# A change to a kernel

A Trainium2 kernel in Tile. Each change is traced through the code before it is run; then its result is given, and at the end why.

## The inputs

From the reference program:

~~~python
D_MODEL = 1024
BATCH = 1
SEQ = 512
DEPTH = 1
F32 = jnp.float32
EPS = 1e-6
MEM_LEN = 256
GRID_W = 64
CONV_W = 3
ML_HEADS = 4
ML_HEAD_DIM = 128
ML_WIDTH = ML_HEADS * ML_HEAD_DIM
ML_CHUNK = 64
NA_HEADS = 8
NA_HEAD_DIM = 64
NA_WIDTH = NA_HEADS * NA_HEAD_DIM
NA_WIN_ROWS_MAX = 8
NA_WIN_COLS = 16
XA_HEADS = 4
XA_HEAD_DIM = 128
XA_WIDTH = XA_HEADS * XA_HEAD_DIM
N_BRANCHES = 3
D_FF = 2816
IN_SPLITS = (ML_WIDTH, ML_WIDTH, ML_WIDTH, ML_WIDTH, 4 * ML_HEADS, 3 * NA_WIDTH, XA_WIDTH, N_BRANCHES * D_MODEL)
IN_WIDTH = sum(IN_SPLITS)
NEG_INIT = -1e30
kernel_name = "hybrid_mlstm_natten_memxattn_block"
_drawn_inputs = setup_inputs
def setup_inputs(seed: int = 0) -> dict:
    key = jax.random.key(seed)
    ks = jax.random.split(key, 24)
    def dense(k, shape, fan_in):
        return jax.random.normal(k, shape, F32) * (fan_in ** -0.5)
    def gain(k, shape):
        return 1.0 + 0.05 * jax.random.normal(k, shape, F32)
    def small(k, shape, scale):
        return scale * jax.random.normal(k, shape, F32)
    L = DEPTH
    return {
        "x": jax.random.normal(ks[0], (BATCH, SEQ, D_MODEL), F32),
        "mem": jax.random.normal(ks[1], (BATCH, MEM_LEN, D_MODEL), F32),
        "mix_norm_g": gain(ks[2], (L, D_MODEL)),
        "w_in": dense(ks[3], (L, D_MODEL, IN_WIDTH), D_MODEL),
        "b_ml_igate": small(ks[4], (L, 2, ML_HEADS), 0.1),
        "b_ml_fgate": jnp.linspace(3.0, 6.0, ML_HEADS, dtype=F32) + small(ks[5], (L, 2, ML_HEADS), 0.1),
        "w_ml_conv": dense(ks[6], (L, CONV_W, 2 * ML_WIDTH), CONV_W),
        "b_ml_conv": small(ks[7], (L, 2 * ML_WIDTH), 0.02),
        "ml_norm_g": gain(ks[8], (L, ML_WIDTH)),
        "na_rpb": small(ks[9], (L, NA_HEADS, 2 * NA_WIN_ROWS_MAX - 1, 2 * NA_WIN_COLS - 1), 0.1),
        "mem_norm_g": gain(ks[10], (L, D_MODEL)),
        "w_mem_kv": dense(ks[11], (L, D_MODEL, 2 * XA_WIDTH), D_MODEL),
        "b_merge_gate": small(ks[12], (L, N_BRANCHES * D_MODEL), 0.02),
        "w_br_ml": dense(ks[13], (L, ML_WIDTH, D_MODEL), ML_WIDTH),
        "w_br_na": dense(ks[14], (L, NA_WIDTH, D_MODEL), NA_WIDTH),
        "w_br_xa": dense(ks[15], (L, XA_WIDTH, D_MODEL), XA_WIDTH),
        "w_out": dense(ks[16], (L, D_MODEL, D_MODEL), D_MODEL),
        "ffn_norm_g": gain(ks[17], (L, D_MODEL)),
        "w_ffn_up": dense(ks[18], (L, D_MODEL, 2 * D_FF), D_MODEL),
        "w_ffn_conv": dense(ks[19], (L, CONV_W, D_FF), CONV_W),
        "b_ffn_conv": small(ks[20], (L, D_FF), 0.02),
        "w_ffn_down": dense(ks[21], (L, D_FF, D_MODEL), D_FF),
        "final_norm_g": gain(ks[22], (D_MODEL,)),
    }
def setup_inputs(seed=0):
    import zlib
    import numpy as np
    out = dict(_drawn_inputs(seed))
    spreads = {}
    factors = {'b_ml_igate': 36.913,
     'b_ml_conv': 8.0,
     'ml_norm_g': 14.486,
     'na_rpb': 26.037,
     'mem_norm_g': 8.0,
     'b_merge_gate': 8.0,
     'b_ffn_conv': 16.286,
     'ffn_norm_g': 4.592}
    for name, (base, spread) in spreads.items():
        noise = np.random.default_rng([zlib.crc32(name.encode()), seed]).standard_normal(out[name].shape)
        drawn = base * np.exp(spread * noise) if base else spread * noise
        out[name] = __import__('jax').numpy.asarray(drawn.astype(out[name].dtype))
    for name, factor in factors.items():
        out[name] = (out[name] * factor).astype(out[name].dtype)
    return out
~~~

## The kernel

This version passes the check below. Parts that the changes do not touch are left out, as marked.

~~~python
import math
from contextlib import ExitStack
import numpy as np
import concourse.bass as bass
import concourse.tile as tile
from concourse import mybir
from concourse.masks import make_identity
from concourse._compat import with_exitstack
F32 = mybir.dt.float32
F32R = mybir.dt.float32r
AF = mybir.ActivationFunctionType
ALU = mybir.AluOpType
AX = mybir.AxisListType
P = 128
S = 512
D = 1024
KT = D // P
NT = S // P
M = 256
DFF = 2816
FT = DFF // P
HF = FT // 2
HB = (HF + 1) // 2
Hf = S // 2
NU = 15
WARM = 14
RM, RB = 0.7, 1.25
RATE = 1.0
EPS = 1e-6
NEG = -1e30
BW = 1088
GAP = 16
HI256 = 48
HWD, HWT = 544, 576
UNIT = 2112
ROWS, GW = 8, 64
CW = (0, 8, 24, 32)
C_ML = (128.0 ** -0.5) / 4.0
XSC = 128.0 ** -0.5
GK = math.sqrt(2.0 / math.pi) * 0.044715
GC = 1.0 / 0.044715
TMC, TMK = (272, 512, 256), (4, 2, 4)
CUTS = ((0, 128, 256, 512, 1024), (0, 1024))
VEC = {}
# ... lines 45 to 49 left out
NVEC = _o
PRODUCTS = (("B11", "T3"), ("B21", "T2", "T1", "T4", "B22"))
QUARTERS = ("B11", "B12", "B21", "B22")
def block_list():
    L = []
    for i in range(4):
        L.append((("mlq", i), 1024))
    for f in range(4):
        L.append((("mlk", f), 1024))
    for c in range(3):
        for h in range(8 // TMK[c]):
            L.append((("tm", c, h), TMK[c] * TMC[c]))
    for n in ("xaq", "o", "memk", "memv", "naq", "nak"):
        for f in range(4):
            L.append(((n, f), 1024))
    for br in range(3):
        for fp in range(4):
            for f in (2 * fp, 2 * fp + 1) if br < 2 else range(8 if fp == 0 else 0):
                L.append((("g", br, f), 1024))
            L.append((("br", br, fp), 1024))
    for f in range(8):
        L.append((("out", f), 1024))
    for hh in range(2):
        for f in range(HF * hh, HF * (hh + 1)):
            L.append((("ua", f), 1024))
            L.append((("uu", f), 1024))
        for p in PRODUCTS[hh]:
            for i in range(HB):
                L.append((("dn", p, i), min(2, HF - 2 * i) * 512))
    return L
BLOCKS = block_list()
BINDEX = {}
# ... lines 82 to 88 left out
QSIZE = P * 512 * HF
QOFF = {}
for _n in QUARTERS:
    QOFF[_n] = _off
    _off += QSIZE
WTOTAL = _off
BCOLS = {n: (lambda k: P) for n in ("mlk", "o", "xaq", "memk", "naq", "nak", "g", "out", "ua", "uu")}
BCOLS.update({n: (lambda k: 512) for n in ("mlq", "memv", "dn")})
BCOLS["tm"] = lambda k: TMC[k[1]]
BCOLS["br"] = lambda k: 256
@with_exitstack
def hybrid_block(ctx, tc, xg, xT, memT, wflat, vecs, gbias, nabias, out):
    nc = tc.nc
    V, A, G, PE, SY = nc.vector, nc.scalar, nc.gpsimd, nc.tensor, nc.sync
    cp = ctx.enter_context(tc.tile_pool(name="cp", bufs=1))
    wp = ctx.enter_context(tc.tile_pool(name="wp", bufs=3))
    up = ctx.enter_context(tc.tile_pool(name="up", bufs=NU))
    sp = ctx.enter_context(tc.tile_pool(name="sp", bufs=7))
    tp = ctx.enter_context(tc.tile_pool(name="tp", bufs=2))
    mmp = ctx.enter_context(tc.tile_pool(name="mmp", bufs=4, space=bass.MemoryType.PSUM))
    atp = ctx.enter_context(tc.tile_pool(name="atp", bufs=4, space=bass.MemoryType.PSUM))
    dp = ctx.enter_context(tc.tile_pool(name="dp", bufs=1, space=bass.MemoryType.DRAM))
    uid = [0]
    def nm(s):
        uid[0] += 1
        return f"{s}_{uid[0]}"
    def unit(dt=F32):
        return up.tile([P, UNIT], dt, tag="unit", name=nm("u"))
    def scr(n=512):
        return sp.tile([P, S], F32, tag="scr", name=nm("s"))[:, :n]
    def tiny(n):
        return tp.tile([P, 32], F32, tag="tiny", name=nm("y"), bufs=12)[:, :n]
    def mmps():
        return mmp.tile([P, 512], F32, tag="mm", name=nm("mm"))
    def atps():
        return atp.tile([P, 512], F32, tag="at", name=nm("at"))
    wsum = {n: dp.tile([QSIZE], F32, name=f"wsum_{n}") for n in ("T1", "T2", "T3", "T4")}
    wide = lambda a: a.rearrange("(p n) -> p n", n=1024)
    quarter = lambda n: wsum[n] if n in wsum else wflat[QOFF[n]:QOFF[n] + QSIZE]
    def sum_steps():
        for d, n in (("T1", "B11"), ("T3", "B12")):
            A.dma_start(wide(wsum[d]), wide(quarter(n)))
            yield
        for d, n in (("T1", "B12"), ("T3", "B22")):
            G.dma_start(wide(wsum[d]), wide(quarter(n)), accum_op=ALU.add, max_dma_last_dim=8192)
            yield
        for d, n, m in (("T2", "T1", "B22"), ("T4", "T2", "B21")):
            G.dma_start(wide(wsum[d]), wide(quarter(n)))
            yield
            G.dma_start(wide(wsum[d]), wide(quarter(m)), accum_op=ALU.add, max_dma_last_dim=8192)
            yield
    sums = sum_steps()
    raws, split = {}, {}
    RAW_AHEAD, SPLIT_AHEAD = 3, 1
    st = {"raw": 0, "split": 0}
    def emit_raw(i):
        key, n = BLOCKS[i]
        _, off, _ = BINDEX[key]
        r = wp.tile([P, BW], F32, tag="raw", name=nm("wr"), bufs=3)
        raws[i] = r
        if i < 2:
            return [(r[:, a:b], wflat[off + P * a:off + P * b].rearrange("(p n) -> p n", p=P))
                    for a, b in zip(CUTS[i], CUTS[i][1:])]
        src = wflat
        if key[0] == "dn":
            src, off = (wsum[key[1]], off) if key[1] in wsum else (wflat, QOFF[key[1]] + off)
        SY.dma_start(r[:, :n], src[off:off + P * n].rearrange("(p n) -> p n", p=P))
    def halves(i):
        n, c = BLOCKS[i][1], BCOLS[BLOCKS[i][0][0]](BLOCKS[i][0])
        k = n // c
        k0 = k if n <= HWD else (k + 1) // 2
        return c, [(0, k0)] + ([(k0, k)] if k0 < k else [])
    def emit_split(i):
        key, n = BLOCKS[i]
        r = raws.pop(i)
        c, hs = halves(i)
        split[i] = []
        for a, b in hs:
            m = (b - a) * c
            h = wp.tile([P, HWT], F32R, tag="hi", name=nm("wh"), bufs=4)
            l = wp.tile([P, HWT], F32R, tag="lo", name=nm("wl"), bufs=4)
# ... lines 170 to 178 left out
            for k in range(a, b):
                q = slice((k - a) * c, (k - a + 1) * c)
                split[i].append((h[:, q], l[:, q]))
    def weights(key):
        i, _, n = BINDEX[key]
        while st["raw"] <= min(i + RAW_AHEAD, len(BLOCKS) - 1):
            emit_raw(st["raw"])
            st["raw"] += 1
        while st["split"] <= min(i + SPLIT_AHEAD, len(BLOCKS) - 1):
            emit_split(st["split"])
            st["split"] += 1
        return split.pop(i)
    def mm3(ps, lh, ll, rh, rl, start, stop):
        PE.matmul(ps, lh, rh, start=start, stop=False)
        PE.matmul(ps, lh, rl, start=False, stop=False)
        st["mm"] = PE.matmul(ps, ll, rh, start=False, stop=stop).ins
    def split_act(h, l, src, scale=1.0):
        A.activation(h, src, AF.Copy, scale=scale)
        V.scalar_tensor_tensor(l, src, scale, h.bitcast(F32), op0=ALU.mult, op1=ALU.subtract)
    vec = cp.tile([P, NVEC], F32, name="vec")
    gb = cp.tile([P, 16], F32, name="gbf")
    def vcol(name, i):
        o = VEC[name] + i
        return vec[:, o:o + 1]
    xk = []
    def load_x(k):
        if k < KT:
            t = scr()
            SY.dma_start(t, xT[k])
            xk.append(t)
    one = nc.const_aps.tensor(1.0, [P, 256], mybir.dt.bfloat16)
    pw = atps()
    for _ in range(WARM):
        PE.matmul(pw[:, :256], one[:, :P], one, start=True, stop=True)
    xgt = cp.tile([P, KT + S], F32, name="xgt")
# ... lines 214 to 231 left out
    A.activation(cp.tile([P, 2], F32, name="first"), nc.const_aps.tensor(1.0, [P, 2], F32), AF.Tanh)
    SY.dma_start(vec, vecs)
    cp.tile([P, GAP], F32, name="gap")
    ident = cp.tile([P, P], F32, name="ident")
    make_identity(nc, ident)
    ones = cp.tile([P, P], F32, name="ones")
    G.memset(ones, 1.0)
    onesr = cp.tile([P, P], F32R, name="onesr")
    G.memset(onesr.bitcast(F32), 1.0)
    nhalf = cp.tile([P, 16], F32, name="nhalf")
    G.memset(nhalf, -0.5)
    msk = []
    for d in range(2):
        sgn = 1 if d == 0 else -1
        m = cp.tile([P, P], F32, name=f"msk{d}")
        G.memset(m, 0.0)
        G.affine_select(out=m, in_=m, compare_op=ALU.is_ge, fill=NEG, base=0,
                        pattern=[[sgn, P]], channel_multiplier=-sgn)
        msk.append(m)
    pads = []
    for i in range(2):
        t = cp.tile([P, 514], F32, name=f"pad{i}")
# ... lines 254 to 256 left out
    mgbh = cp.tile([P, 24], F32, name="mgbh")
    V.tensor_scalar(mgbh, vec[:, VEC["mgb"]:VEC["mgb"] + 24], 0.5, None, op0=ALU.mult)
    ngh = cp.tile([P, 4], F32, name="ngh")
    V.tensor_scalar(ngh, vec[:, VEC["mlng"]:VEC["mlng"] + 4], 0.5, None, op0=ALU.mult)
    def two_parts(acc, ntok):
        h, l = [sp.tile([P, S], F32R, tag="scr", name=nm("s"))[:, :ntok] for _ in range(2)]
        A.activation(h, acc, AF.Copy)
        V.tensor_tensor(l, acc, h.bitcast(F32), op=ALU.subtract)
        return h, l
    def square_sums(parts, ntok):
        ps = atps()
        for i in range(2):
            st["mm"] = PE.matmul(ps[:, :ntok], onesr, parts[i], start=i == 0, stop=i == 1).ins
        return ps
    def rstd_cols(ps, ntok, tag, n=D):
        nt = ntok // P
        v, junk = tiny(nt), scr(P)
        for t in range(nt):
            V.tensor_tensor_reduce(junk, ps[:, t * P:(t + 1) * P], ident, 1.0 / n, 0.0, ALU.mult, ALU.add,
                                   accum_out=v[:, t:t + 1])
        col = cp.tile([P, nt], F32, name=f"rc_{tag}")
        st["pool"] = G.tensor_tensor(col, v, nhalf[:, :nt], op=ALU.pow).ins
        return col
    def rstd_wide(ps, ntok, tag, n=D):
        v, y = scr(ntok), scr(ntok)
        rb = cp.tile([P, ntok], F32, name=f"rb_{tag}", tag=f"rb{ntok}", bufs=1)
        A.activation(v, ps[:, :ntok], AF.Ln, scale=1.0 / n)
        A.activation(y, v, AF.Exp, scale=-0.5)
        V.scalar_tensor_tensor(v, ps[:, :ntok], -0.5 / n, y, op0=ALU.mult, op1=ALU.mult)
        V.tensor_tensor(v, v, y, op=ALU.mult)
        V.scalar_tensor_tensor(rb, v, 1.5, y, op0=ALU.add, op1=ALU.mult)
        return rb
    def row_parts(col, ntok):
        nt = ntok // P
        ch, cl = tp.tile([P, 32], F32R, tag="tiny", name=nm("y"), bufs=12)[:, :nt], tiny(nt)
        A.activation(ch, col, AF.Copy)
        V.tensor_tensor(cl, col, ch.bitcast(F32), op=ALU.subtract)
        dgs = []
        for c in (ch.bitcast(F32), cl):
            dg = sp.tile([P, S], F32R, tag="scr", name=nm("s"))[:, :ntok]
            for t in range(nt):
                V.tensor_scalar(dg[:, t * P:(t + 1) * P], ident, c[:, t:t + 1], None, op0=ALU.mult)
            dgs.append(dg)
        return dgs
    def rstd_row(col, ntok, tag):
        dgs = row_parts(col, ntok)
        pb = atps()
        for n, dg in enumerate(dgs):
            PE.matmul(pb[:, :ntok], onesr, dg, start=n == 0, stop=n == 1)
        rb = cp.tile([P, ntok], F32, name=f"rb_{tag}", tag=f"rb{ntok}", bufs=1)
        A.activation(rb, pb[:, :ntok], AF.Copy)
        return rb
    hx = [unit(F32R) for _ in range(4)]
    XH = [hx[k // 4 * 2][:, (k % 4) * S:(k % 4 + 1) * S] for k in range(KT)]
    XL = [hx[k // 4 * 2 + 1][:, (k % 4) * S:(k % 4 + 1) * S] for k in range(KT)]
    acc = cp.tile([P, S], F32, name="acc_x", tag="acc", bufs=1)
# ... lines 313 to 334 left out
    def x_low(h):
        V.scalar_tensor_tensor(XL[0][:, h], xk[0][:, h], xgt[:, 0:1], XH[0][:, h].bitcast(F32), op0=ALU.mult, op1=ALU.subtract)
    def x_square(k):
        if k == 0:
            A.activation(acc, xk[k], AF.Square)
        else:
            sq = scr()
            A.activation(sq, xk[k], AF.Square)
            V.scalar_tensor_tensor(acc, acc, EPS * D / P if k == 1 else 0.0, sq, op0=ALU.add, op1=ALU.add)
    norm = []
    late = []
    def flush():
        while late:
            late.pop(0)()
    def proj(key, XHs, XLs, n=S, at={}, ps=None):
        ws = weights(key)
        k0 = 0 if ps is None else 1
        if ps is None:
            ps = mmps()
        for k in range(k0, KT):
            mm3(ps[:, :n], ws[k][0], ws[k][1], XHs[k], XLs[k], k == 0, k == KT - 1)
            if k == 1:
                flush()
            if k in at:
                at[k]()
        return ps
    x_part(0)
# ... lines 362 to 396 left out
    rcc = cp.tile([P, NT], F32, name="rcc")
    V.tensor_scalar(rcc, rc, C_ML, None, op0=ALU.mult)
    npad = [0]
    def conv(ps, rbt, w, b, i, n):
        pad = pads[npad[0] % 2]
        npad[0] += 1
        V.tensor_tensor(pad[:, 1:513], ps, rbt, op=ALU.mult)
        t1 = scr()
        A.activation(t1, pad[:, 0:512], AF.Identity, scale=vcol(w, i), bias=vcol(b, i))
        V.scalar_tensor_tensor(t1, pad[:, 1:513], vcol(w, n + i), t1, op0=ALU.mult, op1=ALU.add)
        V.scalar_tensor_tensor(t1, pad[:, 2:514], vcol(w, 2 * n + i), t1, op0=ALU.mult, op1=ALU.add)
        return t1
    def silu2(dst, sl, c):
        th = scr()
        A.activation(th, c, AF.Tanh, scale=0.5)
        V.scalar_tensor_tensor(dst[:, sl], th, 1.0, c, op0=ALU.add, op1=ALU.mult)
# ... lines 413 to 419 left out
    MH = [mh_u[:, k * M:(k + 1) * M] for k in range(KT)]
    ML = [ml_u[:, k * M:(k + 1) * M] for k in range(KT)]
    macc = cp.tile([P, M], F32, name="acc_m")
    def mem_part(kp):
        t = scr()
        SY.dma_start(t.rearrange("p (k m) -> p k m", k=2), memT[:, 2 * kp:2 * kp + 2, :])
        sq = scr()
        A.activation(sq, t, AF.Square)
        for i in range(2):
            k = 2 * kp + i
            split_act(MH[k], ML[k], t[:, i * M:(i + 1) * M], vcol("mem_g", k))
            if k == 0:
                V.scalar_tensor_tensor(macc, sq[:, :M], EPS * D / P, sq[:, M:2 * M], op0=ALU.add, op1=ALU.add)
            elif k > 1:
                V.tensor_tensor(macc, macc, sq[:, i * M:(i + 1) * M], op=ALU.add)
    Gt = cp.tile([P, NT, 16], F32, name="Gt")
# ... lines 436 to 438 left out
    nav_d = dp.tile([S, 1024], F32R, name="nav_d")
    for c in range(3):
# ... lines 441 to 450 left out
        for t in range(NT):
# ... lines 452 to 458 left out
            if c > 0:
                nv = sp.tile([P, S], F32R, tag="scr", name=nm("nv"))[:, :512]
# ... lines 461 to 468 left out
    def load_vwin(hp):
        vw = unit(F32R)
        for b in range(4):
            for hf in range(2):
                i = 2 * b + hf
                for r in range(4):
                    G.dma_start(vw[r * 32:(r + 1) * 32, i * 256:(i + 1) * 256],
                                nav_v[hf, r, CW[b]:CW[b] + 32, hp * 256:(hp + 1) * 256])
        return vw
    ml = {}
    def ml_prep():
        gv = Gt.rearrange("p t (d k h) -> p t d k h", d=2, k=2)
        T4 = lambda a: a.rearrange("p (t d h) -> p t d h", t=4, d=2)
# ... lines 482 to 486 left out
        A.activation(e, af, AF.Exp, scale=-1.0)
        r = tiny(32)
        V.tensor_scalar(r, e, 2.0, None, op0=ALU.add)
        V.reciprocal(r, r)
        z = tiny(32)
        V.tensor_tensor(z, e, r, op=ALU.mult)
        z2 = tiny(32)
        V.tensor_tensor(z2, z, z, op=ALU.mult)
# ... lines 495 to 498 left out
        V.scalar_tensor_tensor(p, p, 1.0, z, op0=ALU.add, op1=ALU.mult)
        mn = tiny(32)
        V.tensor_scalar(mn, f, 0.0, None, op0=ALU.min)
        lf = cp.tile([P, 32], F32, name="lf")
        V.scalar_tensor_tensor(lf, p, -2.0, mn, op0=ALU.mult, op1=ALU.add)
        yield
        lfc = cp.tile([P, NT, 100], F32, name="lfc")
# ... lines 506 to 519 left out
        on = tp.tile([P, 2 * M], F32, tag="nab", name=nm("on"))
# ... lines 521 to 525 left out
        cu = tp.tile([P, 2 * M], F32, tag="nab", name=nm("cu"))
# ... lines 527 to 533 left out
        rd = dp.tile([2, 4, S], F32, name="rd")
# ... lines 535 to 545 left out
        em = cp.tile([P, NT, 36], F32, name="em")
        mc = cp.tile([P, NT, 36], F32, name="mc")
        A.activation(mc, pmv[:, :, 0:36], AF.Copy)
        A.activation(em, pmv[:, :, 0:36], AF.Exp, scale=-1.0)
        def spread():
# ... lines 551 to 554 left out
            tot = cp.tile([P, 4, 2, 4], F32, name="tot")
            V.tensor_copy(tot.rearrange("p t d h -> p (t d h)"), pt[:, :32])
            mh = cp.tile([P, 4, 2, 4], F32, name="mh")
            V.tensor_copy(mh.rearrange("p t d h -> p (t d h)"), pt[:, 64:96])
            V.tensor_tensor(tot, tot, mh, op=ALU.subtract)
            bi = cp.tile([P, 2, 4, 4], F32, name="bi")
            wt = cp.tile([P, 2, 4, 4], F32, name="wt")
            dec = cp.tile([P, 2, 2, 4], F32, name="dec")
# ... lines 563 to 569 left out
        ml.update(rd=rd, em=em)
        late.append(spread)
    def ml_all():
        yield from ml_prep()
        rd, em = ml["rd"], ml["em"]
        def load_R(h):
            R, rm = [], []
            for d in range(2):
                t = tp.tile([P, S], F32, tag="R", name=nm("R"), bufs=4)
                SY.dma_start(t, rd[d, h].partition_broadcast(P))
                R.append(t)
                rm.append(tp.tile([P, S], F32, tag="R", name=nm("R"), bufs=4))
            return R, rm
        def mask(R, rm):
            for d in range(2):
                with tc.issue_after(st["dve"]):
                    V.tensor_tensor(rm[d].rearrange("p (j c) -> p j c", j=4), R[d].rearrange("p (j c) -> p j c", j=4),
                                    msk[d].unsqueeze(1).to_broadcast([P, 4, P]), op=ALU.add)
        def keys(h):
# ... lines 589 to 595 left out
            C = u[:, 774:1548].rearrange("p (d c e) -> p d c e", d=2, c=3)
            def weigh():
                wt = ml["wt"]
                for d in range(2):
                    st["dve"] = V.tensor_tensor(wva[:, d], va[:, d:d + 3, h, 0:129],
                                                wt[:, d, d:d + 3, h:h + 1].to_broadcast([P, 3, 129]), op=ALU.mult).ins
# ... lines 602 to 620 left out
        def weights_J(h, J, R, rm):
# ... lines 622 to 626 left out
            E = tp.tile([P, 4, P], F32, tag="E", name=nm("E"))
# ... lines 628 to 637 left out
            return E, ps
        def values_J(h, J, E, ps, C, H, ss):
            js = slice(J * P, (J + 1) * P)
            pv = ps[:, :260].rearrange("p (d c) -> p d c", d=2)
# ... lines 642 to 654 left out
            A.activation(sq, H[:, js], AF.Square, accum_out=ss[:, J:J + 1])
        def normalise(H, ss):
            v = tiny(4)
            V.tensor_scalar(v, ss, 1.0 / 128.0, EPS, op0=ALU.mult, op1=ALU.add)
            rs = tiny(4)
            G.tensor_tensor(rs, v, nhalf[:, :4], op=ALU.pow)
            for J in range(NT):
                js = slice(J * P, (J + 1) * P)
                V.tensor_scalar(H[:, js], H[:, js], rs[:, J:J + 1], None, op0=ALU.mult)
        def emit_y(h, H):
            pt = atps()
            for J in range(NT):
                js = slice(J * P, (J + 1) * P)
                PE.transpose(pt[:, js], H[:, js], ident)
            y = scr()
            V.scalar_tensor_tensor(y, pt, ngh[:, h:h + 1], so[0][:, h * S:(h + 1) * S], op0=ALU.mult, op1=ALU.mult)
            hs = slice(h * S, (h + 1) * S)
            if not yml:
                yml.extend([unit(F32R), unit(F32R)])
            split_act(yml[0][:, hs], yml[1][:, hs], y)
        prev = None
        E = None
# ... lines 677 to 679 left out
        for h in range(4):
# ... lines 681 to 684 left out
            C = st_h[2]
            yield
            H = tp.tile([P, S], F32, tag="H", name=nm("H"), bufs=4)
            ss = tiny(4)
            mask(R, rm)
            E = weights_J(h, 0, R, rm)
            yield
            for J in range(1, NT):
# ... lines 693 to 697 left out
                E = E2
# ... lines 699 to 707 left out
    def na_all(nq, nk, vw0, yh, yl):
        QZ = [[tp.tile([P, S], F32R, tag="H", name=nm("QZ"), bufs=4) for _ in range(2)] for _ in range(2)]
# ... lines 710 to 712 left out
        def prep(hp):
            qn = nq[:, hp * S:(hp + 1) * S]
            kn = nk[:, hp * S:(hp + 1) * S]
            QL = QZ[hp % 2]
            QS, KS = [], []
            for e in range(2):
                own, oth = slice(64 * e, 64 * e + 64), slice(64 - 64 * e, 128 - 64 * e)
                q2 = tp.tile([P, S], F32R, tag="R", name=nm("QS"), bufs=4)
                k2 = tp.tile([P, S], F32R, tag="R", name=nm("KS"), bufs=4)
# ... lines 722 to 729 left out
        def bias_tile(i):
            bt = tp.tile([P, 2 * M], F32, tag="nab", name=nm("nab"))
            SY.dma_start(bt, nabias[i // 2, i % 2])
            return bt
        def scores(i, ops, bt):
            QS, KS, QL = ops
# ... lines 736 to 758 left out
        def transposes(i, sm):
# ... lines 760 to 763 left out
            for bl in range(2):
                w = tp.tile([P, 4, P], F32R, tag="E", name=nm("w")).rearrange("p a b -> p (a b)")
# ... lines 766 to 771 left out
        def values(i, pp, vw):
            e, bp = (i // 2) % 2, i % 2
            py = atps()
            for bl in range(2):
                for hf in range(2):
                    c = (2 * (2 * bp + bl) + hf) * 256 + e * P
                    PE.matmul(py[:, bl * 256:(bl + 1) * 256], vw[:, c:c + P], pp[bl][:, hf * 256:(hf + 1) * 256],
                              start=hf == 0, stop=hf == 1)
            return py
# ... lines 781 to 819 left out
    def xa_all(xq, mk, mv, yh, yl):
        rt = lambda: tp.tile([P, S], F32R, tag="R", name=nm("X"), bufs=4)
        vv = lambda a: a.rearrange("p (m c) -> p m c", m=2)
        def prep(h):
            q, k = (rt(), rt()), rt()
            split_act(q[0], q[1], xq[:, h * S:(h + 1) * S])
            k = (k[:, :M], k[:, M:])
            split_act(k[0], k[1], mk[:, h * M:(h + 1) * M])
            return q, k
        def prep_v(h):
            v = rt()
            v = (v[:, :M], v[:, M:])
            split_act(vv(v[0]), vv(v[1]), vv(mv)[:, :, h * P:(h + 1) * P])
            return v
# ... lines 834 to 852 left out
        def transposes(tq, sm, pT):
            pt = atps()
            for i in range(2):
                for hf in range(2):
                    PE.transpose(pt[:, (2 * hf + i) * P:(2 * hf + i + 1) * P],
                                 sm[:, i * M + hf * P:i * M + (hf + 1) * P], ident)
            for hf in range(2):
                ms = slice(tq * M, (tq + 1) * M)
                split_act(pT[hf][0][:, ms], pT[hf][1][:, ms], pt[:, hf * M:(hf + 1) * M])
        def values(h, v, pT):
            py = atps()
            for hf in range(2):
                vs = slice(hf * P, (hf + 1) * P)
                mm3(py, v[0][:, vs], v[1][:, vs], pT[hf][0], pT[hf][1], hf == 0, hf == 1)
            hs = slice(h * S, (h + 1) * S)
            split_act(yh[:, hs], yl[:, hs], py)
# ... lines 869 to 871 left out
        for h in range(4):
# ... lines 873 to 877 left out
            pT = [[sp.tile([P, S], F32R, tag="scr", name=nm("s"))[:, :S] for _ in range(2)] for _ in range(2)]
# ... lines 879 to 888 left out
    def step(n=1):
        quota[0] += n
        while quota[0] >= 1 and gens:
            try:
                next(gens[0])
                quota[0] -= 1
            except StopIteration:
                gens.pop(0)
        if not gens:
            quota[0] = 0.0
# ... lines 899 to 907 left out
    for f in range(4):
        ps = proj(("o", f), XH, XL)
        t = scr()
        V.tensor_tensor(t, ps, rb, op=ALU.mult)
        A.activation(t, t, AF.Tanh, scale=0.5)
        if f == 0:
            so.append(unit())
            msum = two_parts(macc, M)
        if f == 1:
            with tc.issue_after(st["mm"]):
                mps = square_sums(msum, M)
            mrb, mrc = rstd_wide(mps, M, "m"), rstd_cols(mps, M, "m")
        V.tensor_scalar(so[0][:, f * S:(f + 1) * S], t, 1.0, None, op0=ALU.add)
        if f % 2:
            next(sums)
# ... lines 923 to 925 left out
    for f in range(4):
        ps = proj(("memk", f), MH, ML, M)
        V.tensor_tensor(mk[:, f * M:(f + 1) * M], ps[:, :M], mrb, op=ALU.mult)
        if f == 1:
            next(sums)
        step(RM)
    pss = [mmps() for _ in range(2)]
    for i in range(4):
        if i == 1:
            next(sums)
        ws = weights(("memv", i))
        for t in range(2):
            tsl = slice(t * P, (t + 1) * P)
            for k in range(2):
                kk = 2 * i + k
                mm3(pss[t], MH[kk][:, tsl], ML[kk][:, tsl], ws[k][0], ws[k][1], kk == 0, kk == KT - 1)
        step(RM)
    for t in range(2):
        A.activation(mv[:, t * 512:(t + 1) * 512], pss[t], AF.Copy, scale=mrc[:, t:t + 1])
    nq, nk = unit(), unit()
    rv = lambda a: a.rearrange("p (r b c) -> p b r c", r=ROWS, b=4)
    for f in range(4):
        ps = proj(("naq", f), XH, XL)
        V.tensor_tensor(nq[:, f * S:(f + 1) * S].rearrange("p (b r c) -> p b r c", r=ROWS, b=4), rv(ps), rv(rb),
                        op=ALU.mult)
        if f % 3 == 0:
            next(sums)
        step(RB)
    for f in range(4):
        ps = proj(("nak", f), XH, XL)
        V.scalar_tensor_tensor(nk[:, f * S:(f + 1) * S], ps, 0.125, rb, op0=ALU.mult, op1=ALU.mult)
        if f % 2:
            next(sums)
        step(RB)
    mg = []
    mgv = lambda f: mg[f // 4][:, (f % 4) * S:(f % 4 + 1) * S]
    ys = {0: yml}
    tags = {0: ("ml_all",), 1: ("xa_all",), 2: ("na_all",)}
    def drain(names):
        while any(g.__name__ in names for g in gens):
            step(1)
# ... lines 967 to 975 left out
        def gate(f, t):
            ps = proj(("g", br, f), XH, XL, at={} if br else {3: lambda: step(RATE / 2)})
            V.tensor_tensor(t, ps, rb, op=ALU.mult)
            A.activation(t, t, AF.Tanh, scale=0.5, bias=mgbh[:, gi * 8 + f:gi * 8 + f + 1])
            step(1 if br else RATE / 2)
            return t
# ... lines 982 to 1007 left out
    GH = [mhu[k // 4 * 2][:, (k % 4) * S:(k % 4 + 1) * S] for k in range(KT)]
    GL = [mhu[k // 4 * 2 + 1][:, (k % 4) * S:(k % 4 + 1) * S] for k in range(KT)]
# ... lines 1010 to 1014 left out
    HH = [h2[k // 4 * 2][:, (k % 4) * S:(k % 4 + 1) * S] for k in range(KT)]
    HL = [h2[k // 4 * 2 + 1][:, (k % 4) * S:(k % 4 + 1) * S] for k in range(KT)]
    acc2 = cp.tile([P, S], F32, name="acc_2", tag="acc", bufs=1)
# ... lines 1018 to 1021 left out
        V.tensor_tensor(x2[f], ps, xr, op=ALU.add)
# ... lines 1023 to 1029 left out
    C = [unit(), unit()]
    def cv(t, f):
        o = t % 2 * D + f * S
        return C[t // 2][:, o:o + S]
    def turn(g):
        t, f = g % NT, g // NT
        pt = atps()
        for i in range(4):
            PE.transpose(pt[:, i * P:(i + 1) * P], x2[4 * f + i][:, t * P:(t + 1) * P], ident)
        A.activation(cv(t, f), pt, AF.Copy)
    pieces = [("R", 4), ("H", 4), ("nab", 2), ("E", 1)]
    r0 = [tp.tile([P, S], F32, tag=tag, name=nm("r"), **({} if n < 4 else {"bufs": 4})) for tag, k in pieces for n in [k] for _ in range(k)]
    one_, two_ = slice(0, Hf), slice(Hf, S)
    def parts():
        us = [unit(F32R) for _ in range(3)]
        at = lambda i: us[i // 8][:, i % 8 * Hf:(i % 8 + 1) * Hf]
        return [at(2 * k) for k in range(HF)], [at(2 * k + 1) for k in range(HF)]
    def product(name, ab, banks, first, hold=0, then={}):
        ah, al = ab
        ws = []
        for i in range(HB):
            ws += weights(("dn", name, i))
            if i == 0:
                flush()
            for g in then.get(i, ()):
                g()
            for k in range(2 * i, len(ws)):
                for t in range(2):
                    if k < HF - hold or t == 0:
                        tile_mm(ah[k], al[k], ws[k], banks[t], t, first and k == 0)
        for k in range(HF - hold, HF):
            tile_mm(ah[k], al[k], ws[k], banks[1], 1, first and k == 0)
    def tile_mm(ah, al, w, bank, t, start):
        ts = slice(t * P, (t + 1) * P)
        PE.matmul(bank, ah[:, ts], w[0], start=start, stop=False, skip_group_check=True)
        PE.matmul(bank, ah[:, ts], w[1], start=False, stop=False, skip_group_check=True)
        PE.matmul(bank, al[:, ts], w[0], start=False, stop=True, skip_group_check=True)
    def gather(banks, a, f, op):
        for t in range(2):
            c = cv(2 * a + t, f)
            V.tensor_tensor(c, c, banks[t], op=op)
    ss = [tiny(2) for _ in range(NT)]
    def squares(t, f):
        sq = scr()
        A.activation(sq, cv(t, f), AF.Square, scale=D ** -0.5, accum_out=ss[t][:, f:f + 1])
    def gain(t, f):
        G.tensor_tensor(cv(t, f), cv(t, f), gfin[:, f * S:(f + 1) * S], op=ALU.mult)
    def finish(t):
        col = tiny(1)
        v = tiny(1)
        V.tensor_scalar(v, ss[t][:, 0:1], EPS, ss[t][:, 1:2], op0=ALU.add, op1=ALU.add)
        G.tensor_tensor(col, v, nhalf[:, :1], op=ALU.pow)
        for f in range(2):
            A.activation(cv(t, f), cv(t, f), AF.Copy, scale=col)
        SY.dma_start(out[t * P:(t + 1) * P, :], C[t // 2][:, t % 2 * D:(t % 2 + 1) * D])
    for hh in range(2):
        if hh == 0:
            a11, s3 = parts(), parts()
        else:
            ru = [unit() for _ in range(3)]
            r1 = [ru[j // 4][:, j % 4 * S:(j % 4 + 1) * S] for j in range(HF)]
            a12, s1 = parts(), parts()
        for j in range(HF):
            f = HF * hh + j
            if f == 0:
                wa, wu = weights(("ua", f)), weights(("uu", f))
                pa, pu = mmps(), mmps()
                for k in range(KT):
# ... lines 1098 to 1107 left out
            else:
                pa = pa1 if f == 1 else proj(("ua", f), HH, HL)
                if 2 <= f < 10:
                    turn(f - 2)
            c = conv(pa, rb2, "ffw", "ffb", f, FT)
            sq = scr()
            A.activation(sq, c, AF.Square)
            V.scalar_tensor_tensor(sq, sq, GC, c, op0=ALU.add, op1=ALU.mult)
            A.activation(sq, sq, AF.Tanh, scale=GK)
            V.scalar_tensor_tensor(c, sq, 1.0, c, op0=ALU.add, op1=ALU.mult)
            G.tensor_tensor(c, c, rb2, op=ALU.mult)
            if f > 0:
                pu = pu1 if f == 1 else proj(("uu", f), HH, HL)
            r = (r1 if hh else r0)[j]
            V.tensor_tensor(r, pu, c, op=ALU.mult)
            if hh == 0:
                split_act(a11[0][j], a11[1][j], r[:, one_], 0.5)
                G.tensor_tensor(r[:, one_], r[:, one_], r[:, two_], op=ALU.subtract)
                late.append(lambda j=j, r=r: split_act(s3[0][j], s3[1][j], r[:, one_], 0.5))
            else:
                q = r0[j]
                split_act(a12[0][j], a12[1][j], r[:, one_], 0.5)
                G.tensor_tensor(q[:, two_], q[:, two_], r[:, two_], op=ALU.subtract)
                late.append(lambda j=j, q=q: split_act(s1[0][j], s1[1][j], q[:, two_], 0.5))
                G.tensor_tensor(q[:, one_], q[:, one_], r[:, two_], op=ALU.add)
                G.tensor_tensor(r[:, one_], r[:, one_], q[:, one_], op=ALU.subtract)
        if hh == 0:
            pa_, pd = [atps() for _ in range(2)], [mmps() for _ in range(2)]
            product("B11", a11, pa_, True)
            product("T3", s3, pd, True, then={0: [lambda: gather(pa_, 0, 0, ALU.add)]})
            late.append(lambda b=pd: (gather(b, 1, 0, ALU.add), gather(b, 1, 1, ALU.subtract)))
    pd, pc = [mmps() for _ in range(2)], [atps() for _ in range(2)]
    s2, gfin = parts(), unit()
    SY.dma_start(gfin[:, :D], gbias[16:].partition_broadcast(P))
    def slices(ab, src, cols, scale, i0=0):
        d = {}
        for j in range(HF):
            d.setdefault(min(i0 + j // 2, HB - 1), []).append(lambda j=j: split_act(ab[0][j], ab[1][j], src[j][:, cols], scale))
        return d
    def ready(f, *ts):
        for t in ts:
            squares(t, f)
            gain(t, f)
    def at(d, i, *fs):
        d.setdefault(i, []).extend(fs)
        return d
    product("B21", a12, pd, True, then=slices(s2, r0, one_, -0.5))
    a22 = parts()
    product("T2", s2, pa_, False, then=at(slices(a22, r1, two_, 0.5, 1), 1, lambda: gather(pd, 0, 0, ALU.add),
                                          lambda: ready(0, 0, 1)))
    s4 = parts()
    product("T1", s1, pc, True, then=at(slices(s4, r1, one_, 0.5, 1), 0, lambda: gather(pa_, 0, 1, ALU.subtract),
                                        lambda: gather(pa_, 1, 1, ALU.subtract)))
    product("T4", a22, pa_, False, then={0: [lambda: gather(pc, 1, 1, ALU.add), lambda: ready(1, 2, 3)]})
    product("B22", s4, pc, False, hold=3, then={0: [lambda: gather(pa_, 1, 0, ALU.add), lambda: ready(0, 2, 3),
                                                    lambda: finish(2), lambda: finish(3)]})
    for t in range(2):
        V.tensor_tensor(cv(t, 1), cv(t, 1), pc[t], op=ALU.add)
        if t == 0:
            squares(0, 1)
            gain(0, 1)
            finish(0)
    s0 = tiny(1)
    V.tensor_scalar(s0, ss[1][:, 0:1], EPS, None, op0=ALU.add)
    squares(1, 1)
    col = tiny(1)
    v = tiny(1)
    V.tensor_tensor(v, s0, ss[1][:, 1:2], op=ALU.add)
    G.tensor_tensor(col, v, nhalf[:, :1], op=ALU.pow)
    oa, ob = scr(), scr()
    A.activation(oa[:, :256], cv(1, 0)[:, :256], AF.Copy, scale=col)
    V.tensor_scalar(oa[:, 256:], cv(1, 0)[:, 256:], col, None, op0=ALU.mult)
    SY.dma_start(out[P:2 * P, :512], oa)
    V.scalar_tensor_tensor(ob[:, :256], cv(1, 1)[:, :256], col, gfin[:, S:S + 256], op0=ALU.mult, op1=ALU.mult)
    V.scalar_tensor_tensor(ob[:, 256:], cv(1, 1)[:, 256:], col, gfin[:, S + 256:D], op0=ALU.mult, op1=ALU.mult)
    A.dma_start(out[P:2 * P, 512:], ob)
def _tiles(a):
    return a.reshape(-1, P, a.shape[1]).transpose(1, 0, 2)
# ... lines 1186 to 1200 left out
    for key, n in BLOCKS:
# ... lines 1202 to 1241 left out
    wflat = np.concatenate(parts)
# ... lines 1243 to 1257 left out
        cols = CW[b] + kc
# ... lines 1259 to 1268 left out
def kernel(**inputs):
    import concourse.bacc as _bacc
    from concourse.bass_utils import run_bass_kernel_spmd as _run
    inp = {k: np.asarray(v) for k, v in inputs.items()}
    arrays = {k: np.ascontiguousarray(v) for k, v in _layout(inp).items()}
    nc = _bacc.Bacc("TRN2", target_bir_lowering=False, num_devices=1, dynamic_dma_scratch_size=8192)
    args = {k: nc.dram_tensor(k, v.shape, mybir.dt.from_np(v.dtype), kind="ExternalInput").ap() for k, v in arrays.items()}
    out = nc.dram_tensor("out", (S, D), F32, kind="ExternalOutput").ap()
    with tile.TileContext(nc) as tc:
        hybrid_block(tc, out=out, **args)
    r = _run(nc, [arrays], core_ids=[0])
    return r.results[0]["out"].reshape(1, S, D)
~~~

## The check

Each version is built for the chip and then run in the instruction-level simulator with its race detector on. The run must end, and the outputs must be finite and agree with the reference within bounds. A version can fail by a data race, a semaphore race, a deadlock, NaN or inf, wrong values, a read of memory that it has not written, or a refusal by the build. The simulator fills memory that was never written with NaN and refuses most reads of bytes that still belong to an earlier tile. Tile gives a tile its slot at its first write; tiles of one tag take their slots in the order in which the code first writes them, while other ready work may be reordered; a deadlock over slots is found when the kernel is built.

## Change 1, to the kernel above

~~~diff
--- before.py
+++ after.py
@@ -48,6 +48,7 @@
     VEC[_n] = _o
     _o += _w
 NVEC = _o
+SUMS = {"xaq": 0.5, "o": 0.5, "memk": 0.5, "naq": 0.5, "nak": 0.5, ("g", 0): 0.5, "out": 0.5, "ua": 0.5}
 PRODUCTS = (("B11", "T3"), ("B21", "T2", "T1", "T4", "B22"))
 QUARTERS = ("B11", "B12", "B21", "B22")
 def block_list():
@@ -87,6 +88,7 @@
     BINDEX[_k] = (_i, _off, _n)
     _off += P * _n
 QSIZE = P * 512 * HF
+QCUT = (0, P * 512 * 4, P * 512 * 8, QSIZE)
 QOFF = {}
 for _n in QUARTERS:
     QOFF[_n] = _off
@@ -122,22 +124,32 @@
         return mmp.tile([P, 512], F32, tag="mm", name=nm("mm"))
     def atps():
         return atp.tile([P, 512], F32, tag="at", name=nm("at"))
-    wsum = {n: dp.tile([QSIZE], F32, name=f"wsum_{n}") for n in ("T1", "T2", "T3", "T4")}
+    wsum = {(n, c): dp.tile([QCUT[c + 1] - QCUT[c]], F32, name=f"wsum_{n}_{c}") for n in PRODUCTS[0][1:] + PRODUCTS[1][1:4] for c in range(3)}
     wide = lambda a: a.rearrange("(p n) -> p n", n=1024)
-    quarter = lambda n: wsum[n] if n in wsum else wflat[QOFF[n]:QOFF[n] + QSIZE]
+    def quarter(n, c):
+        return wide(wsum[n, c] if (n, c) in wsum else wflat[QOFF[n] + QCUT[c]:QOFF[n] + QCUT[c + 1]])
     def sum_steps():
-        for d, n in (("T1", "B11"), ("T3", "B12")):
-            A.dma_start(wide(wsum[d]), wide(quarter(n)))
-            yield
-        for d, n in (("T1", "B12"), ("T3", "B22")):
-            G.dma_start(wide(wsum[d]), wide(quarter(n)), accum_op=ALU.add, max_dma_last_dim=8192)
-            yield
-        for d, n, m in (("T2", "T1", "B22"), ("T4", "T2", "B21")):
-            G.dma_start(wide(wsum[d]), wide(quarter(n)))
-            yield
-            G.dma_start(wide(wsum[d]), wide(quarter(m)), accum_op=ALU.add, max_dma_last_dim=8192)
-            yield
+        for d, n, m in (("T3", "B12", "B22"), ("T1", "B11", "B12"), ("T2", "T1", "B22"), ("T4", "T2", "B21")):
+            for i in range(6):
+                after = yield
+                c = i % 3
+                mark = G.tensor_copy(tiny(1), after[:, 0:1].bitcast(F32)).ins
+                with tc.issue_after(mark):
+                    if i < 3:
+                        G.dma_start(quarter(d, c), quarter(n, c))
+                    else:
+                        G.dma_start(quarter(d, c), quarter(m, c), accum_op=ALU.add, max_dma_last_dim=8192)
     sums = sum_steps()
+    next(sums)
+    nsum = [0.0]
+    def sum_step(rate, ws):
+        nsum[0] += rate
+        if nsum[0] >= 1:
+            nsum[0] -= 1
+            try:
+                sums.send(ws[0][1])
+            except StopIteration:
+                pass
     raws, split = {}, {}
     RAW_AHEAD, SPLIT_AHEAD = 3, 1
     st = {"raw": 0, "split": 0}
@@ -151,7 +163,8 @@
                     for a, b in zip(CUTS[i], CUTS[i][1:])]
         src = wflat
         if key[0] == "dn":
-            src, off = (wsum[key[1]], off) if key[1] in wsum else (wflat, QOFF[key[1]] + off)
+            c = key[2] // 2
+            src, off = (wsum[key[1], c], off - QCUT[c]) if (key[1], c) in wsum else (wflat, QOFF[key[1]] + off)
         SY.dma_start(r[:, :n], src[off:off + P * n].rearrange("(p n) -> p n", p=P))
     def halves(i):
         n, c = BLOCKS[i][1], BCOLS[BLOCKS[i][0][0]](BLOCKS[i][0])
@@ -348,6 +361,8 @@
             late.pop(0)()
     def proj(key, XHs, XLs, n=S, at={}, ps=None):
         ws = weights(key)
+        if (key[0], key[1]) in SUMS or key[0] in SUMS:
+            sum_step(SUMS.get(key[0]) or SUMS[key[:2]], ws)
         k0 = 0 if ps is None else 1
         if ps is None:
             ps = mmps()
@@ -918,21 +933,15 @@
                 mps = square_sums(msum, M)
             mrb, mrc = rstd_wide(mps, M, "m"), rstd_cols(mps, M, "m")
         V.tensor_scalar(so[0][:, f * S:(f + 1) * S], t, 1.0, None, op0=ALU.add)
-        if f % 2:
-            next(sums)
         step(RB)
     mkv = unit()
     mk, mv = mkv[:, 0:1024], mkv[:, 1024:2048]
     for f in range(4):
         ps = proj(("memk", f), MH, ML, M)
         V.tensor_tensor(mk[:, f * M:(f + 1) * M], ps[:, :M], mrb, op=ALU.mult)
-        if f == 1:
-            next(sums)
         step(RM)
     pss = [mmps() for _ in range(2)]
     for i in range(4):
-        if i == 1:
-            next(sums)
         ws = weights(("memv", i))
         for t in range(2):
             tsl = slice(t * P, (t + 1) * P)
@@ -948,14 +957,10 @@
         ps = proj(("naq", f), XH, XL)
         V.tensor_tensor(nq[:, f * S:(f + 1) * S].rearrange("p (b r c) -> p b r c", r=ROWS, b=4), rv(ps), rv(rb),
                         op=ALU.mult)
-        if f % 3 == 0:
-            next(sums)
         step(RB)
     for f in range(4):
         ps = proj(("nak", f), XH, XL)
         V.scalar_tensor_tensor(nk[:, f * S:(f + 1) * S], ps, 0.125, rb, op0=ALU.mult, op1=ALU.mult)
-        if f % 2:
-            next(sums)
         step(RB)
     mg = []
     mgv = lambda f: mg[f // 4][:, (f % 4) * S:(f % 4 + 1) * S]
@@ -1068,20 +1073,42 @@
         for t in range(2):
             c = cv(2 * a + t, f)
             V.tensor_tensor(c, c, banks[t], op=op)
-    ss = [tiny(2) for _ in range(NT)]
-    def squares(t, f):
+    sv = cp.tile([P, 3 * NT], F32, name="sv")
+    ss = [sv[:, 2 * t:2 * t + 2] for t in range(NT)]
+    def squares(src, t, f):
         sq = scr()
-        A.activation(sq, cv(t, f), AF.Square, scale=D ** -0.5, accum_out=ss[t][:, f:f + 1])
+        A.activation(sq, src, AF.Square, scale=D ** -0.5, accum_out=ss[t][:, f:f + 1])
     def gain(t, f):
         G.tensor_tensor(cv(t, f), cv(t, f), gfin[:, f * S:(f + 1) * S], op=ALU.mult)
-    def finish(t):
+    def ready(f, *ts):
+        for t in ts:
+            squares(cv(t, f), t, f)
+            gain(t, f)
+    def early(t, f):
+        v = sv[:, 2 * NT + t:2 * NT + t + 1]
+        V.tensor_scalar(v, ss[t][:, f:f + 1], EPS, None, op0=ALU.add)
+        return v
+    def power(t, v, f):
         col = tiny(1)
-        v = tiny(1)
-        V.tensor_scalar(v, ss[t][:, 0:1], EPS, ss[t][:, 1:2], op0=ALU.add, op1=ALU.add)
-        G.tensor_tensor(col, v, nhalf[:, :1], op=ALU.pow)
-        for f in range(2):
-            A.activation(cv(t, f), cv(t, f), AF.Copy, scale=col)
+        V.tensor_tensor(col, ss[t][:, f:f + 1], v, op=ALU.add)
+        G.tensor_tensor(col, col, nhalf[:, :1], op=ALU.pow)
+        return col
+    def finish(t, v):
+        col = power(t, v, 0)
+        A.activation(cv(t, 0), cv(t, 0), AF.Copy, scale=col)
+        V.tensor_scalar(cv(t, 1), cv(t, 1), col, None, op0=ALU.mult)
         SY.dma_start(out[t * P:(t + 1) * P, :], C[t // 2][:, t % 2 * D:(t % 2 + 1) * D])
+    def split_half(ab, j, src, eng=V):
+        A.activation(ab[0][j], src, AF.Copy)
+        eng.tensor_tensor(ab[1][j], src, ab[0][j].bitcast(F32), op=ALU.subtract)
+    def slices(ab, src, cols, i0, eng=V):
+        d = {}
+        for j in range(HF):
+            d.setdefault(min(i0 + j // 2, HB - 1), []).append(lambda j=j: split_half(ab, j, src[j][:, cols], eng))
+        return d
+    def also(d, i, *fs):
+        d.setdefault(i, []).extend(fs)
+        return d
     for hh in range(2):
         if hh == 0:
             a11, s3 = parts(), parts()
@@ -1115,72 +1142,61 @@
             V.scalar_tensor_tensor(sq, sq, GC, c, op0=ALU.add, op1=ALU.mult)
             A.activation(sq, sq, AF.Tanh, scale=GK)
             V.scalar_tensor_tensor(c, sq, 1.0, c, op0=ALU.add, op1=ALU.mult)
-            G.tensor_tensor(c, c, rb2, op=ALU.mult)
+            (V if j == HF - 1 else G).tensor_tensor(c, c, rb2, op=ALU.mult)
             if f > 0:
                 pu = pu1 if f == 1 else proj(("uu", f), HH, HL)
-            r = (r1 if hh else r0)[j]
-            V.tensor_tensor(r, pu, c, op=ALU.mult)
-            if hh == 0:
-                split_act(a11[0][j], a11[1][j], r[:, one_], 0.5)
-                G.tensor_tensor(r[:, one_], r[:, one_], r[:, two_], op=ALU.subtract)
-                late.append(lambda j=j, r=r: split_act(s3[0][j], s3[1][j], r[:, one_], 0.5))
-            else:
-                q = r0[j]
-                split_act(a12[0][j], a12[1][j], r[:, one_], 0.5)
-                G.tensor_tensor(q[:, two_], q[:, two_], r[:, two_], op=ALU.subtract)
-                late.append(lambda j=j, q=q: split_act(s1[0][j], s1[1][j], q[:, two_], 0.5))
-                G.tensor_tensor(q[:, one_], q[:, one_], r[:, two_], op=ALU.add)
-                G.tensor_tensor(r[:, one_], r[:, one_], q[:, one_], op=ALU.subtract)
+            def gated(j=j, pu=pu, c=c):
+                r, q = (r1 if hh else r0)[j], r0[j]
+                V.scalar_tensor_tensor(r, pu, 0.5, c, op0=ALU.mult, op1=ALU.mult)
+                if hh == 0:
+                    split_half(a11, j, r[:, one_])
+                    G.tensor_tensor(r[:, one_], r[:, two_], r[:, one_], op=ALU.subtract)
+                    late.append(lambda: split_half(s3, j, r[:, one_]))
+                else:
+                    split_half(a12, j, r[:, one_])
+                    G.tensor_tensor(q[:, two_], q[:, two_], r[:, two_], op=ALU.subtract)
+                    late.append(lambda: split_half(s1, j, q[:, two_]))
+                    G.tensor_tensor(q[:, one_], q[:, one_], r[:, two_], op=ALU.subtract)
+                    G.tensor_tensor(r[:, one_], r[:, one_], q[:, one_], op=ALU.add)
+            if j < HF - 1:
+                gated()
         if hh == 0:
             pa_, pd = [atps() for _ in range(2)], [mmps() for _ in range(2)]
-            product("B11", a11, pa_, True)
-            product("T3", s3, pd, True, then={0: [lambda: gather(pa_, 0, 0, ALU.add)]})
-            late.append(lambda b=pd: (gather(b, 1, 0, ALU.add), gather(b, 1, 1, ALU.subtract)))
+            product("B11", a11, pa_, True, then={1: [gated]})
+            product("T3", s3, pd, True, then={1: [lambda: gather(pa_, 0, 0, ALU.add)]})
+            late.append(lambda b=pd: (gather(b, 1, 0, ALU.subtract), gather(b, 1, 1, ALU.add)))
     pd, pc = [mmps() for _ in range(2)], [atps() for _ in range(2)]
     s2, gfin = parts(), unit()
     SY.dma_start(gfin[:, :D], gbias[16:].partition_broadcast(P))
-    def slices(ab, src, cols, scale, i0=0):
-        d = {}
-        for j in range(HF):
-            d.setdefault(min(i0 + j // 2, HB - 1), []).append(lambda j=j: split_act(ab[0][j], ab[1][j], src[j][:, cols], scale))
-        return d
-    def ready(f, *ts):
-        for t in ts:
-            squares(t, f)
-            gain(t, f)
-    def at(d, i, *fs):
-        d.setdefault(i, []).extend(fs)
-        return d
-    product("B21", a12, pd, True, then=slices(s2, r0, one_, -0.5))
+    product("B21", a12, pd, True, then=also(slices(s2, r0, one_, 1), 1, gated))
     a22 = parts()
-    product("T2", s2, pa_, False, then=at(slices(a22, r1, two_, 0.5, 1), 1, lambda: gather(pd, 0, 0, ALU.add),
-                                          lambda: ready(0, 0, 1)))
+    product("T2", s2, pa_, False, then=also(slices(a22, r1, two_, 1, G), 1, lambda: gather(pd, 0, 0, ALU.add),
+                                            lambda: ready(0, 0, 1)))
     s4 = parts()
-    product("T1", s1, pc, True, then=at(slices(s4, r1, one_, 0.5, 1), 0, lambda: gather(pa_, 0, 1, ALU.subtract),
-                                        lambda: gather(pa_, 1, 1, ALU.subtract)))
-    product("T4", a22, pa_, False, then={0: [lambda: gather(pc, 1, 1, ALU.add), lambda: ready(1, 2, 3)]})
-    product("B22", s4, pc, False, hold=3, then={0: [lambda: gather(pa_, 1, 0, ALU.add), lambda: ready(0, 2, 3),
-                                                    lambda: finish(2), lambda: finish(3)]})
-    for t in range(2):
-        V.tensor_tensor(cv(t, 1), cv(t, 1), pc[t], op=ALU.add)
-        if t == 0:
-            squares(0, 1)
-            gain(0, 1)
-            finish(0)
-    s0 = tiny(1)
-    V.tensor_scalar(s0, ss[1][:, 0:1], EPS, None, op0=ALU.add)
-    squares(1, 1)
-    col = tiny(1)
-    v = tiny(1)
-    V.tensor_tensor(v, s0, ss[1][:, 1:2], op=ALU.add)
-    G.tensor_tensor(col, v, nhalf[:, :1], op=ALU.pow)
+    product("T1", s1, pc, True, then=also(slices(s4, r1, one_, 1, G), 1, lambda: gather(pa_, 0, 1, ALU.subtract),
+                                          lambda: gather(pa_, 1, 1, ALU.subtract)))
+    product("T4", a22, pa_, False, then={1: [lambda: gather(pc, 1, 1, ALU.add), lambda: ready(1, 2, 3)]})
+    vs = {}
+    def last_residual():
+        PE.matmul(pc[1], ident, cv(1, 1), start=False, stop=False, skip_group_check=True)
+    product("B22", s4, pc, False, hold=5, then={
+        1: [lambda: gather(pa_, 1, 0, ALU.add), lambda: ready(0, 2, 3)],
+        2: [lambda: vs.update({t: early(t, t // 2) for t in range(NT)})],
+        3: [last_residual, lambda: finish(2, vs[2])],
+        4: [lambda: finish(3, vs[3])]})
+    V.tensor_tensor(cv(0, 1), cv(0, 1), pc[0], op=ALU.add)
+    squares(cv(0, 1), 0, 1)
+    col = power(0, vs[0], 1)
+    V.tensor_scalar(cv(0, 0), cv(0, 0), col, None, op0=ALU.mult)
+    V.scalar_tensor_tensor(cv(0, 1), cv(0, 1), col, gfin[:, S:D], op0=ALU.mult, op1=ALU.mult)
+    SY.dma_start(out[:P, :], C[0][:, :D])
+    squares(pc[1], 1, 1)
+    col = power(1, vs[1], 1)
     oa, ob = scr(), scr()
-    A.activation(oa[:, :256], cv(1, 0)[:, :256], AF.Copy, scale=col)
-    V.tensor_scalar(oa[:, 256:], cv(1, 0)[:, 256:], col, None, op0=ALU.mult)
-    SY.dma_start(out[P:2 * P, :512], oa)
-    V.scalar_tensor_tensor(ob[:, :256], cv(1, 1)[:, :256], col, gfin[:, S:S + 256], op0=ALU.mult, op1=ALU.mult)
-    V.scalar_tensor_tensor(ob[:, 256:], cv(1, 1)[:, 256:], col, gfin[:, S + 256:D], op0=ALU.mult, op1=ALU.mult)
-    A.dma_start(out[P:2 * P, 512:], ob)
+    A.activation(oa, cv(1, 0), AF.Copy, scale=col)
+    A.dma_start(out[P:2 * P, :S], oa)
+    V.scalar_tensor_tensor(ob, pc[1], col, gfin[:, S:D], op0=ALU.mult, op1=ALU.mult)
+    SY.dma_start(out[P:2 * P, S:], ob)
 def _tiles(a):
     return a.reshape(-1, P, a.shape[1]).transpose(1, 0, 2)
 def _layout(inp):
~~~

### Trace

1. Hunks in order.
- `SUMS`: a rate of 0.5 per `proj` key.
- `QCUT`: cuts at 0, 4, 8 and 11 k-tiles of 128×512.
- `wsum`: 3 DRAM tiles per name, names from `PRODUCTS[0][1:] + PRODUCTS[1][1:4]`. `sum_steps` becomes 4×6 DMAs on G, each behind a `G.tensor_copy` into a `tiny` tile that reads the `lo` tile `ws[0][1]`.
- `emit_raw`: chunk `c = key[2] // 2`, offset `off - QCUT[c]`.
- `proj` calls `sum_step`; the `next(sums)` calls go.
- `sv` replaces the `tiny` `ss`; new `early`, `power`, `finish`, `split_half`, `slices`, `also`.
- `gated` folds in 0.5, flips signs, and is deferred for j=10. The `then` indices move, and the `gather` signs change.
- Tail: `hold=5`, `last_residual` into `pc[1]`, new output code.

2. Names and chunks. `PRODUCTS[0][1:]` = T3; `PRODUCTS[1][1:4]` = T2, T1, T4. Block ("dn",p,i) holds k-tiles 2i, 2i+1. i=0,1 gives c=0; i=2,3 gives c=1; i=4,5 gives c=2 (k 8..10, three tiles). For i=5 with off = 128·1024·5 = 655360, minus QCUT[2] = 524288 leaves 131072, plus 128·512 = 196608, the chunk's size. The `BINDEX` lines are left out; the old `(wsum[key[1]], off)` shows `off` relative to the quarter. `wide` rows: 256, 256, 192. Each chunk has its copy at i=c and its add at i=c+3; T2 follows T1 and T4 follows T2, all on tracked tiles.

3. Are all 24 DMAs traced before their reads? `next(sums)` primes, each `send` emits one DMA; 24 sends need 48 calls. Calls: xaq 4, o 4, memk 4, naq 4, nak 4, ("g",0) 8, out 8 = 44 at most before "ua". Correction of the sum: 4·5 = 20, +8 = 28, +8 = 36, so 18 sends. "ua": f=0 uses `weights` directly, f=1 uses `pa1` from left-out lines, f=2..10 gives 9 calls. At the end of hh=0: 45 or 46 calls, 22 or 23 sends. T3 is sends 1-6, so it is complete before its first `emit_raw`. hh=1 adds 11 calls, reaching 48 by f=13. The hh=1 "dn" raws are emitted 3 blocks ahead of ("uu",21), far later. Whether xaq, g and out all pass through `proj` is partly in left-out lines; even without the 8 "out" calls the total is 28+9+11 = 48. The 24th send raises `StopIteration` after its DMA, caught; later sends raise it again and are caught. `SUMS.get("g")` is None, so `SUMS[("g",0)]` is used.

4. The old generator had 8 yields, and 9 printed `next` calls plus left-out ones; recount of yields: 2+2+4 = 8; printed calls o 2, memk 1, memv 1, naq 2 (f=0,3), nak 2 = 8. All eight are removed, so no hidden `next(sums)` remains to send None.

5. The mark. `after[:, 0:1].bitcast(F32)` is SBUF, written in `emit_split` before `weights` returns; GpSimd may read it. `tiny(1)` takes one of 12 slots, is written once and never read, so it frees at once. Can it close a slot cycle? It needs a free slot while long-lived tinies are held (`ss` per head, `rstd_cols` `v`); the four tail `ss` tinies moved to `sv`, which lowers the load. The DMAs queue on G behind the mark. An add DMA at i+3 waits only for DMAs issued earlier. Its wait does stall G, but on nothing downstream. No cycle appears in printed lines.

6. Algebra. With 0.5 folded in, call A11=r0 one_, A21=r0 two_, A12=r1 one_, A22=r1 two_. Old: s3=A11−A21, s1=A21−A22, q one_=A11−A21+A22, s2=−that, s4=A12−q one_. New: s3=A21−A11, the negative; the gathers flip from (add, subtract) to (subtract, add), equal. q one_ = A21−A11−A22 = old s2, split with no scale. r one_ = A12 + that = old s4. s1 unchanged. All match.

7. Deferred `gated`, hh=0. `then={1:[gated]}` traces it at i=1 of B11; a11[10] is read at i=5. `pu` (mm tag) is held until then; `pd` takes its slots at first write in T3, later. `c` is a `scr` tile; no `scr` is allocated in between. `late` gets the s3[10] split. It is flushed at i=0 of T3, before k=10 reads it. The closure's `j` is a default argument, `hh` is still 0. `r[:, one_]` for j=10 is final before that flush.

8. Deferred `gated`, hh=1. `also(slices(s2, r0, one_, 1), 1, gated)`: j→min(1+j//2,5); j=0,1 at i=1, j=8,9,10 at i=5. `gated` at i=1 writes q[10] one_ before the s2[10] split at i=5, and a12[10] before k=10. `hh` stays 1 after the loop. The s1[10] split is flushed at T2 i=0. The s1[9] split is flushed by `proj` at j=10 or at B21 i=0. PSUM: `pu`(j=10) holds one mm slot, `pd` two, four in all suffice; `pa` was freed by `conv`. Units: s2's first write moves later, not earlier.

9. Later slices. a22 and s4 use `eng=G` with an F32R output: `eng.tensor_tensor(ab[1][j], src, ...)`. All operands are SBUF. The Trainium skill does not say whether GpSimd may write float32r; the kernel's memset on `onesr` goes through `bitcast(F32)`, and `emit_split` is left out. This stays open as a refusal risk. All slices land by i=5 of the product before their reader.

10. PSUM groups. `pa_` accumulates B11, T2, T4 with `start=False`. `gather(pa_, ...)` at i=1 of T3 and T1 is traced before the next accumulation; `gather(pc,1,1)` at T4 i=1 precedes B22. The Trainium skill's PSUM page states that a synchronised read in mid-group is allowed. `last_residual` adds `ident.T @ cv(1,1)` in fp32 to `pc[1]` with `start=False`; T1 set the bits on all 512 columns of that bank, so it adds. `cv(1,1)` had its last write at T1 i=1 and is ungained, as the sum needs. With `hold=5`, k=6..10 of bank 1 run after the loop, so `ws` of blocks 3,4,5 stay live. Each dn block has n=1024 > HWD, so two halves: k=6..10 needs 5 `hi` tiles against `bufs=4`.

11. Follow that. The tile for k=10 needs a slot while k=6,7,8,9 hold four. k=6's tile is released only after its bank-1 matmul. The bank-0 matmul of k=10 is traced before it. On a strict program-order queue that is a cycle. The scheduler may reorder ready work: the bank-1 matmuls for k=6 depend on `pc[1]`'s earlier writes (k≤5, `last_residual`), s4[6] and `ws[6]`, not on bank 0's k=10. Beside `ident` and the earlier accesses to `pc[1]`, `last_residual` needs only `cv(1,1)`. So k=6 on bank 1 is ready, can be placed while k=10 waits, and frees the slot. `tile_mm` sets no `issue_after`. No true cycle exists; old `hold=3` needed three tiles, so this path is new. Allocation is at first write, and the scheduler orders PE work, so the forecast is that it resolves.

12. Statistics. `early(t, t//2)` at i=2: t=0,1 read ss[:,0] from `ready(0,0,1)`; t=2,3 read ss[:,1] from `ready(1,2,3)`. `finish` uses f=0, written at i=1 by `ready(0,2,3)`. Tail t=0,1 use f=1 after `squares`. cv(0,0), cv(1,0) were gained; the f=1 halves take `gfin[:, S:D]`. `pc[1]` is read by A, then V, which waits on `col`; one PSUM input each.

13. Weighing. No fault is certain. The riskiest new access is the fifth live `hi`/`lo` tile under `hold=5`; it is closed only because `tile_mm(ah[k], al[k], ws[k], banks[1], 1, ...)` depends on nothing in bank 0 and may be moved ahead. A deadlock at build is the main alternative, the F32R write on G second. The forecast is a narrow pass.

Verdict before the run: it passes the check (chance of passing: 57 in 100).

### Result

The version passed the check. It also gave the right result on a Trainium2 chip.

## Why change 1 passed

A near version read memory that it had not written, or went out of bounds:

~~~text
RuntimeError: Attempt to read data for sbuf tensor sv_5544 (id: 924) accessed memory that's uninitialized
~~~

From that version to this one:

~~~diff
--- before.py
+++ after.py
@@ -1182,5 +1182,5 @@
     product("B22", s4, pc, False, hold=5, then={
         1: [lambda: gather(pa_, 1, 0, ALU.add), lambda: ready(0, 2, 3)],
-        2: [lambda: vs.update({t: early(t, t < 2 and 0 or 1) for t in range(NT)})],
+        2: [lambda: vs.update({t: early(t, t // 2) for t in range(NT)})],
         3: [last_residual, lambda: finish(2, vs[2])],
         4: [lambda: finish(3, vs[3])]})
~~~

The tightest read is the pre-sum of the final norm's statistics. `ss[t]` is `sv[:, 2 * t:2 * t + 2]`, and `early(t, f)` reads `ss[t][:, f:f + 1]` at i=2 of B22.

By then `ready(0, 0, 1)` has written columns 0 and 2, `ready(1, 2, 3)` columns 5 and 7, and `ready(0, 2, 3)` columns 4 and 6. Columns 1 and 3 are first written in the tail, by `squares(cv(0, 1), 0, 1)` and `squares(pc[1], 1, 1)`. `early(t, t // 2)` gives f = 0, 0, 1, 1 and reads columns 0, 2, 5, 7, all written. `power` later adds the other half of each pair.

The near version's `t < 2 and 0 or 1` is 1 for every t, because 0 is false in Python. It reads columns 1 and 3 before their writers, which fits the message's uninitialized read of `sv_5544`. The message names no instruction; `early(0, 1)` is likely the first. The rule comes from the code and the message: a column must be written before it is read. On a chip (not run) tiles 0 and 1 would lose their f=0 sum and take stale bytes.

The five held weight halves against `bufs=4` under `hold=5` built without deadlock, and the chip result was right.

The trace in hindsight. Step 12 decided it, matching each `early` read to its `ready`.

False words:
- Step 3, "= 44 at most": 36, corrected there.
- Step 3, "3 blocks ahead of ("uu",21)": the first such raw is emitted at ("uu",20), three blocks ahead of ("dn","B21",0).
- Step 4, "9 printed `next` calls": 8, corrected there.
- Step 10, "accumulates B11, T2, T4 with `start=False`": B11 is called with `first` True, so its k=0 matmul starts each bank; only T2 and T4 have no start.
- Step 10, "Each dn block has n=1024": i=5 has 512, one half; the count of 5 tiles stands.

Step 2 rested on left-out `BINDEX` lines, step 3 on left-out `proj` calls, step 11 on a guess about the scheduler. The result settles two doubts: `hold=5` does not deadlock, though no run shows the mechanism, and the F32R write on G builds and gives right values on the chip.

To carry over. When a change moves a partial sum earlier and picks its column by an expression, evaluate the expression for every index and match each column to a writer traced before it. `cond and 0 or 1` never yields 0.
